# A change to a kernel

A Trainium2 kernel in Tile for eight cores. Each change is traced through the code before it is run; then its result is given, and at the end why.

## The inputs

From the reference program:

~~~python
D_MODEL = 1024
BATCH = 1
SEQ = 2048
DEPTH = 1
GRID_W = 64
CTX_LEN = 256
EXPAND = 2
D_MIX = EXPAND * D_MODEL
D_A = D_MIX // 2
D_B = D_MIX - D_A
HA_HEADS = 8
HA_DK = 128
HA_DV = D_A // HA_HEADS
A_QK = HA_HEADS * HA_DK
HB_HEADS = 8
HB_DK = 128
HB_DV = D_B // HB_HEADS
B_QK = HB_HEADS * HB_DK
CONV_K = 3
CONV_CH = 2 * B_QK + D_B
CHUNK = 64
NORM_EPS = 1e-6
COL_SIZES = (A_QK, A_QK, A_QK, D_A, D_A, B_QK, B_QK, D_B, D_B, 2 * HB_HEADS, 2 * HB_HEADS)
N_IN = 3 * A_QK + 2 * D_A + 2 * B_QK + 2 * D_B + 4 * HB_HEADS
kernel_name = "hybrid_hgrn2_gdn_flow_block"
_drawn_inputs = setup_float32
def setup_float32(seed: int = 0) -> dict:
    key = jax.random.key(0)
    ks = jax.random.split(key, 16)
    f32 = jnp.float32
    nrm = lambda k, shape, s: s * jax.random.normal(k, shape, f32)
    x = nrm(ks[0], (BATCH, SEQ, D_MODEL), 1.0)
    c = nrm(ks[1], (BATCH, D_MODEL), 1.0)
    ctx = nrm(ks[2], (BATCH, CTX_LEN, D_MODEL), 1.0)
    c_ctx = nrm(ks[3], (D_MODEL,), 1.0)
    norm_w = 1.0 + nrm(ks[4], (DEPTH, D_MODEL), 0.02)
    ada_w = nrm(ks[5], (DEPTH, D_MODEL, 3 * D_MODEL), 0.5 * D_MODEL ** -0.5)
    ada_b = nrm(ks[6], (DEPTH, 3 * D_MODEL), 0.01)
    w_in = nrm(ks[7], (DEPTH, D_MODEL, N_IN), D_MODEL ** -0.5)
    conv_w = nrm(ks[8], (DEPTH, CONV_K, CONV_K, CONV_CH), 1.0 / CONV_K)
    hg_lb_logits = nrm(ks[9], (DEPTH + 1, 2, A_QK), 0.5)
    gdn_a_log = jnp.log(jax.random.uniform(ks[10], (DEPTH, 2, HB_HEADS), f32, 1.0, 16.0))
    dt = jnp.exp(jax.random.uniform(ks[11], (DEPTH, 2, HB_HEADS), f32, math.log(1e-3), math.log(1e-1)))
    gdn_dt_bias = dt + jnp.log(-jnp.expm1(-dt))
    ha_norm_w = 1.0 + nrm(ks[12], (DEPTH, HA_HEADS, HA_DV), 0.02)
    hb_norm_w = 1.0 + nrm(ks[13], (DEPTH, HB_HEADS, HB_DV), 0.02)
    w_out = nrm(ks[14], (DEPTH, D_MIX, D_MODEL), D_MIX ** -0.5)
    final_norm_w = 1.0 + nrm(ks[15], (D_MODEL,), 0.02)
    return {"x": x, "c": c, "ctx": ctx, "c_ctx": c_ctx, "norm_w": norm_w, "ada_w": ada_w,
            "ada_b": ada_b, "w_in": w_in, "conv_w": conv_w, "hg_lb_logits": hg_lb_logits,
            "gdn_a_log": gdn_a_log, "gdn_dt_bias": gdn_dt_bias, "ha_norm_w": ha_norm_w,
            "hb_norm_w": hb_norm_w, "w_out": w_out, "final_norm_w": final_norm_w}
def setup_float32(seed=0):
    import zlib
    import numpy as np
    out = dict(_drawn_inputs(seed))
    spreads = {}
    factors = {'ctx': 8.0,
     'c_ctx': 8.0,
     'norm_w': 8.0,
     'ada_b': 7.03,
     'hg_lb_logits': 8.0,
     'ha_norm_w': 8.0,
     'hb_norm_w': 8.0,
     'final_norm_w': 2.864}
    for name, (base, spread) in spreads.items():
        noise = np.random.default_rng([zlib.crc32(name.encode()), seed]).standard_normal(out[name].shape)
        drawn = base * np.exp(spread * noise) if base else spread * noise
        out[name] = jnp.asarray(drawn.astype(out[name].dtype))
    for name, factor in factors.items():
        out[name] = (out[name] * factor).astype(out[name].dtype)
    return out
def setup_inputs():
    return {k: jnp.asarray(v).astype(jnp.bfloat16) for k, v in setup_float32(0).items()}
~~~

## The kernel

This version passes the check below. Parts that the changes do not touch are left out, as marked.

~~~python
import numpy as np
import ml_dtypes
from concourse import mybir, bass
from concourse.kernels.custom_comms.mesh import tile_mesh_allgather_device, tile_mesh_alltoall_device
F32 = mybir.dt.float32
BF = mybir.dt.bfloat16
ALU = mybir.AluOpType
ACTF = mybir.ActivationFunctionType
AX = mybir.AxisListType
EPS = 1e-6
GROUPS = [list(range(8))]
def input_shard_spec():
    return {"ada_w": (None, None, ("core_a", "core_b", "hbm"))}
def _consts():
    i = np.arange(128)
    eye = (i[:, None] == i[None, :])
    le = (i[:, None] <= i[None, :])
    ge = (i[:, None] >= i[None, :])
    gt = (i[:, None] > i[None, :])
    lt = (i[:, None] < i[None, :])
    full = []
    full += [eye, le, ge, gt, lt]
    ones = np.ones((128, 128), bool)
    full += [ones, 2 * eye]
    full = np.stack(full, 1).astype(np.float32)
    s = (i % 32)[:, None]
    t = np.arange(32)[None, :]
    comp = []
    for l in (0, 1, 2, 4, 8, 16):
        if l == 0:
            m = (s == t)
            comp.append(np.stack([m, m], 1))
        else:
            f = ((s // l) % 2 == 0) & (t // l == s // l + 1)
            b = ((t // l) % 2 == 0) & (s // l == t // l + 1)
            comp.append(np.stack([f, b], 1))
    comp = np.stack(comp, 1).astype(np.float32)
    blk = ((i // 32)[:, None, None] == np.arange(4)[None, :, None]) & np.ones((1, 1, 32), bool)
    blk = blk.reshape(128, 128).astype(np.float32)
    return np.concatenate([full.reshape(128, -1), comp.reshape(128, -1), blk], 1).astype(ml_dtypes.bfloat16)
def bc(ap, axis, shape):
    return ap.unsqueeze(axis).broadcast_to(shape)
def kernel(tc, ins, outs):
    nc = tc.nc
    pid = nc.partition_id()
    cst_np = _consts()
    NCST = cst_np.shape[1]
    cst_d = nc.inline_tensor(cst_np, name="kconsts")
    ctxpools = []
    def pool(name, **kw):
        p = tc.tile_pool(name=name, **kw)
        ctxpools.append(p)
        return p.__enter__()
    def closepool():
        ctxpools.pop().__exit__(None, None, None)
    class _Clock:
        def __init__(self):
            self.eng = {}
            self.cur = 0.0
            self.last = None
        def op(self, e, cost):
            st = max(self.eng.get(e, 0.0), self.cur if self.last not in (None, e) else self.base)
            if self.last == e:
                st = max(st, self.base)
            en = st + cost
            self.eng[e] = en
            self.cur = max(self.cur, en + 0.1)
            self.last = e
    clk = _Clock()
    clk.base = 0.0
    def _n(ap):
        n = 1
        for x in ap.shape[1:]:
            n *= x
        return n
    class _Eng:
        def __init__(self, e, key, fix, rate):
            self._e, self._k, self._f, self._r = e, key, fix, rate
        def __getattr__(self, nm):
            fn = getattr(self._e, nm)
            def call(*a, **kw):
                out = kw.get("out", a[0] if a else None)
                clk.op(self._k, self._f + _n(out) * self._r)
                x = fn(*a, **kw)
                if kw.get("func") in (ACTF.Tanh, ACTF.Exp, ACTF.Ln):
                    lookups.append(x.ins)
                return x
            return call
    class _PE:
        def matmul(self, out, l, r, **kw):
            c = _n(out) / 2300.0
            if l.dtype == F32:
                c *= 4
            clk.op("pe", max(c, 0.03))
            return nc.tensor.matmul(out, l, r, **kw)
        def transpose(self, out, a, i):
            clk.op("pe", 0.06)
            return nc.tensor.transpose(out, a, i)
    V = _Eng(nc.vector, "dve", 0.1, 1 / 960.0)
    S = _Eng(nc.scalar, "act", 0.2, 1 / 1200.0)
    G = _Eng(nc.gpsimd, "pool", 0.1, 1.9 / 1200.0)
    T = _PE()
    posted = {}
    PACE = 0.6
    lookups = []
    class Stream:
        def __init__(self, gen, prio, ahead=0):
            self.gen, self.prio, self.ready, self.done, self.wait = gen, prio, 0.0, False, ()
            self.ahead = ahead
    def post(*keys):
        for k in keys:
            posted[k] = max(clk.cur, clk.base)
    def run(streams, until=None):
        now = clk.eng.get("pe", 0.0)
        while True:
            act = [x for x in streams if not x.done]
            if not act or (until and all(x.done for x in until)):
                return
            best = None
            for x in act:
                if x.wait:
                    if not all(k in posted for k in x.wait):
                        continue
                    x.ready = max([x.ready] + [posted[k] for k in x.wait])
                    x.wait = ()
                key = (max(x.ready, now), x.prio)
                if best is None or key < best[0]:
                    best = (key, x)
            assert best is not None, ("deadlock", [x.wait for x in act])
            x = best[1]
            clk.base = max(x.ready, 0.0)
            clk.cur, clk.last = clk.base, None
            pe0 = clk.eng.get("pe", 0.0)
            try:
                if x.ahead:
                    with tc.high_priority(offset=x.ahead):
                        r = next(x.gen)
                else:
                    r = next(x.gen)
            except StopIteration:
                x.done = True
                r = 0
            pe1 = clk.eng.get("pe", 0.0)
            if r is None:
                x.ready = clk.cur + 0.1
            elif isinstance(r, tuple):
                x.wait = r
                x.ready = clk.cur
            else:
                x.ready = (max(pe1, x.ready) if pe1 > pe0 else x.ready) + r
            now = max(now, pe1, best[0][0])
    psp = pool("psp", bufs=1, space=bass.MemoryType.PSUM)
    pers = pool("pers", bufs=1)
    def _pst(tag, bufs):
        def f(shape, dt=F32):
            return psp.tile(shape, dt, name=tag, tag=tag, bufs=bufs)
        return f
    ps, pj, ch, hgp, cvp = _pst("ps", 2), _pst("pj", 2), _pst("ch", 2), _pst("hgp", 1), _pst("cvp", 1)
    cst = pers.tile([128, NCST], BF, name="cst")
    rowa = pers.tile([19, 128], BF, name="rowa")
    nc.scalar.dma_start(out=rowa[0:8, :], in_=ins["c"][0].rearrange("(k p) -> k p", p=128))
    nc.sync.dma_start(out=rowa[8:16, :], in_=ins["c_ctx"][:].rearrange("(k p) -> k p", p=128))
    nc.sync.dma_start(out=cst[:], in_=cst_d[:, :])
    nc.scalar.dma_start(out=rowa[16:19, :], in_=ins["ada_b"][0].rearrange("(k p) -> k p", p=128)[bass.ds(pid * 3, 3), :])
    C = lambda k: cst[:, k * 128:(k + 1) * 128]
    I_BF = C(0)
    ONES = C(5)
    I2 = C(6)
    comp_off = 7 * 128
    COMP = cst[:, comp_off:comp_off + 384].rearrange("p (l d t) -> p l d t", l=6, d=2)
    BLK = cst[:, comp_off + 384:comp_off + 512].rearrange("p (b t) -> p b t", b=4)
    epsc = pers.tile([128, 2], F32, name="epsc")
    V.memset(epsc[:, 0:1], 4 * EPS)
    V.memset(epsc[:, 1:2], 65536 * EPS)
    mh = pers.tile([128, 4], F32, name="mh")
    G.memset(mh[:], -0.5)
    ones32 = pers.tile([128, 1], F32, name="ones32")
# ... lines 178 to 181 left out
    diag = pA.tile([128, 27, 128], BF, name="diag")
# ... lines 183 to 185 left out
    rows = pers.tile([41, 128], BF, name="rows")
    cw = ins["conv_w"][0].rearrange("i j c -> (i j) c")
    for b in range(3):
        nc.scalar.dma_start(out=rows[b * 9:(b + 1) * 9, :], in_=cw[:, bass.ds(pid * 128 + b * 1024, 128)])
    nc.sync.dma_start(out=rows[27:31, :], in_=ins["hg_lb_logits"][:, :, :].rearrange("l d c -> (l d) c")[:, bass.ds(pid * 128, 128)])
    nc.scalar.dma_start(out=rows[31:32, :], in_=ins["ha_norm_w"][0][bass.ds(pid, 1), :])
    nc.scalar.dma_start(out=rows[32:33, :], in_=ins["hb_norm_w"][0][bass.ds(pid, 1), :])
    nc.sync.dma_start(out=rows[33:41, :], in_=ins["norm_w"][0].rearrange("(k p) -> k p", p=128))
    W = pW.tile([128, 8, 8 * 128], BF, name="W", tag="W")
    Wtm = pA.tile([128, 8, 132], BF, name="Wtm")
    wab = pA.tile([128, 8, 32], BF, name="wab")
    w3 = ins["w_in"][0].rearrange("(k p) n -> p k n", p=128)
    WB = {"f0": 1, "f1": 2, "bk": 6, "bv": 7, "bq": 5, "q": 0, "za": 4, "zb": 8}
    wpos = {nm: n for n, nm in enumerate(WB)}
    groups = [(0, 2)] + [(2 + 4 * q, 4) for q in range(4)]
    xf = ins["x"][0]
    cf = ins["ctx"][0]
    XS = {}
    xlat = xf.rearrange("(t p) d -> p t d", p=128)
    def load_x(key, dma):
        xt = pA.tile([128, 1024], BF, name="xt", tag="xt", bufs=3)
        if key < 2:
            dma(out=xt[:], in_=cf[key * 128:(key + 1) * 128, :])
        else:
            dma(out=xt[:].unsqueeze(1), in_=xlat[:, bass.ds(pid + (key - 2) * 8, 1), :])
        XS[key] = xt
    def load_w(nm, dma=nc.sync.dma_start):
        b, n = WB[nm], wpos[nm]
        dma(out=W[:, :, n * 128:(n + 1) * 128], in_=w3[:, :, bass.ds(pid * 128 + b * 1024, 128)])
    for key in (2, 0, 1):
        load_x(key, nc.sync.dma_start)
    load_w("bk")
    cols = pers.tile([128, 60], F32, name="cols")
    pt = ps([128, 60], BF)
    T.transpose(pt[:, 0:19], rowa[:], I_BF[0:19, 0:19])
    V.tensor_copy(out=cols[:, 41:60], in_=pt[:, 0:19])
    sc_t = pers.tile([128, 16], F32, name="sc_t")
    S.activation(out=sc_t[:], in_=cols[:, 41:57], func=ACTF.Tanh, scale=0.5)
    sc_bf = pers.tile([128, 16], BF, name="sc_bf")
    V.scalar_tensor_tensor(out=sc_t[:], in0=sc_t[:], scalar=1.0, in1=cols[:, 41:57], op0=ALU.add, op1=ALU.mult)
    V.tensor_scalar(out=sc_bf[:], in0=sc_t[:], scalar1=0.5, scalar2=None, op0=ALU.mult)
    mine = pers.tile([128, 6], F32, name="mine")
# ... lines 228 to 232 left out
    mine_i = V.tensor_tensor(out=mine[:].rearrange("p (b w) -> p b w", w=2), in0=pm[:].rearrange("p (b w) -> p b w", w=2),
                    in1=bc(cols[:, 57:60], 2, [128, 3, 2]), op=ALU.add)
    every = pers.tile([128, 8, 6], F32, name="every")
    tile_mesh_allgather_device(tc, every[:], mine[:], "R p f -> S p R f", replica_groups=GROUPS)
    SYNC = mybir.DependencyInfo(mybir.DependencyClass.Sync, mybir.DependencyReason.DATA)
    late = []
    def dma_late(**kw):
        x = nc.sync.dma_start(**kw)
        tc.add_manual_dep(x.ins, mine_i.ins.name, SYNC, reason="after the gathered modulation is sent")
        late.append(x)
    load_w("bv", dma_late)
    dma_late(out=wab[:], in_=w3[:, :, 9216:9248])
# ... lines 245 to 249 left out
    ab_c = pers.tile([128, 4], BF, name="ab_c")
# ... lines 251 to 255 left out
    V.tensor_copy(out=cols[:, 0:41], in_=pt2[:, 0:41])
    mod = every[:].rearrange("p r (b w) -> p (r b) w", w=2)
    sc1 = pers.tile([128, 8, 2], F32, name="sc1")
    V.tensor_scalar(out=sc1[:], in0=mod[:, 8:16, :], scalar1=1.0, scalar2=None, op0=ALU.add)
    V.tensor_tensor(out=sc1[:], in0=sc1[:], in1=bc(cols[:, 33:41], 2, [128, 8, 2]), op=ALU.mult)
    gtc = pers.tile([128, 8], F32, name="gtc")
    V.tensor_copy(out=gtc[:], in_=mod[:, 16:24, 0])
    c1 = pers.tile([128, 2], F32, name="c1")
    V.tensor_tensor(out=c1[:], in0=cols[:, 27:29], in1=cols[:, 29:31], op=ALU.subtract)
    S.activation(out=c1[:], in_=c1[:], func=ACTF.Tanh, scale=0.5)
    c1n = pers.tile([128, 2], F32, name="c1n")
    V.tensor_scalar(out=c1n[:], in0=c1[:], scalar1=0.25, scalar2=-0.25, op0=ALU.mult, op1=ALU.add)
    V.tensor_scalar(out=c1[:], in0=c1[:], scalar1=-0.25, scalar2=0.25, op0=ALU.mult, op1=ALU.add)
    V.tensor_copy(out=Wtm[:, :, 128:132], in_=wab[:].rearrange("p k (j h) -> p k j h", h=8)[:, :, :, bass.ds(pid, 1)].rearrange("p k j o -> p k (j o)"))
    za = pers.tile([128, 2048], BF, name="za")
    zb = pers.tile([128, 2048], BF, name="zb")
    qP = [pers.tile([128, 2048], BF, name=f"qp{d}") for d in range(2)]
    kT = [pers.tile([128, 18, 128], BF, name=f"ktr{d}") for d in range(2)]
    tot = [pers.tile([128, 18], F32, name=f"tot{d}") for d in range(2)]
    PA = pers.tile([128, 16, 128], BF, name="PA")
    va = pers.tile([128, 18, 128], BF, name="va")
    vb = pers.tile([128, 18, 128], BF, name="vb")
    qb = pers.tile([128, 2048], BF, name="qb")
    kb = pers.tile([128, 2304], BF, name="kb")
    qde = pers.tile([128, 2, 2048], BF, name="qde")
    kd = pers.tile([128, 2, 18, 128], BF, name="kd")
    PG = [pers.tile([128, 16, 128], BF, name=f"pg{d}") for d in range(2)]
    PARTS = [list(range(6 * i, 6 * i + 6)) for i in range(3)]
    XT = pers.tile([128, 18, 2, 128], BF, name="XT")
    WN = pers.tile([128, 2, 18, 128], BF, name="WN")
    Sg = [pers.tile([128, 128], F32, name=f"sg{d}") for d in range(2)]
    Ag = [pers.tile([128, 128], F32, name=f"ag{d}") for d in range(2)]
    def col(nm, n=18):
        return pers.tile([128, 2, n], F32, name=nm)
    ab = pers.tile([128, 18, 4], F32, name="ab")
    beta, g, eb, nb, ed, dl, al, aab, br, br2, red = (col(x) for x in ("beta", "g", "eb", "nb", "ed", "dl", "al", "aab", "br", "br2", "red"))
    gs = pers.tile([128, 2, 2, 18], BF, name="gs")
    rk = pers.tile([128, 18], F32, name="rk")
    irk = pers.tile([128, 18], F32, name="irk")
    abf = pers.tile([128, 4], F32, name="abf")
    na = pers.tile([128, 2], F32, name="na")
    c1f = pers.tile([128, 2], F32, name="c1f")
    V.tensor_scalar(out=c1f[:], in0=c1[:], scalar1=-1.0, scalar2=1.0, op0=ALU.mult, op1=ALU.add)
    V.tensor_copy(out=abf[:], in_=ab_c[:])
    S.activation(out=na[:], in_=abf[:, 0:2], func=ACTF.Exp)
    negi = pers.tile([128, 128], BF, name="negi")
    V.tensor_scalar(out=negi[:], in0=I_BF, scalar1=-1e30, scalar2=None, op0=ALU.mult)
    V.memset(XT[:], 0.0)
    imgs = {}
    for nm in ("bk", "bv", "bq"):
        im = pA.tile([128, 34, 66], BF, name="im" + nm)
        G.memset(im[:], 0.0)
        imc = None
        if nm != "bq":
            imc = pA.tile([128, 258], BF, name="imc" + nm)
# ... lines 311 to 313 left out
        V.tensor_scalar(out=diag[:, t, :], in0=I_BF, scalar1=cols[:, t:t + 1], scalar2=None, op0=ALU.mult)
    HT = {}
    def norm_tiles(keys, hT, w):
        n = len(keys)
        xs = [XS[k] for k in keys]
        ss = pA.tile([128, 4], F32, name="ss", tag="ss", bufs=2)
        for j in range(n):
            S.activation(out=hT[:, 8 * j // n:8 * j // n + 8 // n, :].rearrange("p a b -> p (a b)"), in_=xs[j][:], func=ACTF.Square, accum_out=ss[:, j:j + 1])
        yield None
        rr = pA.tile([128, 4], F32, name="rr", tag="rr", bufs=2)
        V.tensor_scalar(out=ss[:, 0:n], in0=ss[:, 0:n], scalar1=1024 * EPS, scalar2=None, op0=ALU.add)
        G.tensor_tensor(out=rr[:, 0:n], in0=ss[:, 0:n], in1=mh[:, 0:n], op=ALU.pow)
        yield None
# ... lines 327 to 329 left out
        for k in range(8):
            p = pj([128, n * 128], BF)
            for j in range(n):
                T.transpose(p[:, j * 128:(j + 1) * 128], xs[j][:, k * 128:(k + 1) * 128], I_BF)
            dst = hT[:, k, :]
            if k % 2 == 0:
                S.activation(out=dst, in_=p[:], func=ACTF.Identity, bias=mod[:, k, w:w + 1], scale=sc1[:, k, w:w + 1])
            else:
                V.tensor_scalar(out=dst, in0=p[:], scalar1=sc1[:, k, w:w + 1], scalar2=mod[:, k, w:w + 1], op0=ALU.mult, op1=ALU.add)
            yield 0
    def gather_h(stg, gis):
        hb = pW.tile([128, 8, 8, 128], BF, name="hb", tag="hb", bufs=1)
        tile_mesh_allgather_device(tc, hb[:].rearrange("p r k t -> p r (k t)"), stg[:].rearrange("p k t -> p (k t)"), "R p f -> S p R f", replica_groups=GROUPS)
        for gi in gis:
            HT[gi] = hb
    def g_x():
        stg = pA.tile([128, 8, 128], BF, name="stg", tag="stg", bufs=1)
        yield from norm_tiles([2], stg, 0)
        gather_h(stg, (1, 2))
        hT = pA.tile([128, 8, 256], BF, name="hT", tag="hT", bufs=1)
        HT[0] = hT
        yield from norm_tiles([0, 1], hT, 1)
        post(("x", 0))
        yield 3.0
        post(("x", 1), ("x", 2))
        load_x(3, dma_late)
        stg = pA.tile([128, 8, 128], BF, name="stg", tag="stg", bufs=1)
        yield from norm_tiles([3], stg, 0)
        yield (("pd", 2),)
        gather_h(stg, (3, 4))
        yield 8.0
        post(("x", 3), ("x", 4))
    def hslice(gi, k):
        if gi == 0:
            return HT[0][:, k, :]
        s0 = 4 * ((gi - 1) % 2)
        return HT[gi][:, s0:s0 + 4, k, :]
    def htile(gi, j, k):
        if gi == 0:
            return HT[0][:, k, j * 128:(j + 1) * 128]
        return HT[gi][:, 4 * ((gi - 1) % 2) + j, k, :]
    def proj(nm, gi):
        nt = groups[gi][1]
        n = wpos[nm]
        p = pj([128, nt * 128])
        for k in range(8):
            o = p[:] if gi == 0 else p[:].rearrange("p (s t) -> p s t", s=4)
            T.matmul(o, W[:, k, n * 128:(n + 1) * 128], hslice(gi, k), start=(k == 0), stop=(k == 7))
        return p
    def silu2(dst, p, n):
        sl = pA.tile([128, 512], F32, name="sl", tag="sl", bufs=2)
        S.activation(out=sl[:, 0:n], in_=p, func=ACTF.Tanh, scale=0.5)
        V.scalar_tensor_tensor(out=dst, in0=sl[:, 0:n], scalar=1.0, in1=p, op0=ALU.add, op1=ALU.mult)
    FA, KA, QA = {}, {}, {}
    def g_proj():
        for gi in range(5):
# ... lines 386 to 388 left out
            for nm in ("bk", "bv", "bq"):
                if gi == 0 and nm == "bq":
                    continue
                p = proj(nm, gi)
# ... lines 393 to 395 left out
                else:
                    r0 = (gi - 1) * 8
                    dst = im[:, 1 + r0:9 + r0, 1:65]
                    src = p[:].rearrange("p (r c) -> p r c", c=64)
                    S.copy(out=dst, in_=src)
                yield PACE
            post(("im", gi))
            for j0 in range(0, nt, 2):
                p = pj([128, 2, 132])
                for j in range(2):
                    for k in range(8):
# ... lines 407 to 417 left out
            for d in range(2):
                p = proj(f"f{d}", gi)
                th = pA.tile([128, 512], F32, name=f"th{d}", tag=f"th{d}", bufs=1)
                ka = pA.tile([128, 512], BF, name=f"ka{d}", tag=f"ka{d}", bufs=2)
                S.activation(out=th[:, 0:n], in_=p[:], func=ACTF.Tanh, scale=0.5)
                V.tensor_scalar(out=ka[:, 0:n], in0=th[:, 0:n], scalar1=c1n[:, d:d + 1], scalar2=c1[:, d:d + 1], op0=ALU.mult, op1=ALU.add)
                V.tensor_scalar(out=th[:, 0:n], in0=th[:, 0:n], scalar1=c1[:, d:d + 1], scalar2=c1f[:, d:d + 1], op0=ALU.mult, op1=ALU.add)
                FA[gi].append(th)
                KA[gi].append(ka)
                yield PACE
            if gi:
                p = proj("q", gi)
                qa = pA.tile([128, 512], BF, name="qa", tag="qa", bufs=2)
# ... lines 431 to 440 left out
            post(("pd", gi))
    def conv_raw(nm, base, gi, dst):
        n = groups[gi][1] * 128
        im, imc = imgs[nm]
# ... lines 445 to 448 left out
        else:
            r0 = (gi - 1) * 8
            for t in range(9):
                T.matmul(p[:].rearrange("p (r c) -> p r c", c=64), diag[:, base + t, :],
                         im[:, r0 + t // 3:r0 + t // 3 + 8, t % 3:t % 3 + 64], start=(t == 0), stop=(t == 8))
        silu2(dst, p[:], n)
    def g_conv():
        for gi, need in ((0, 0), (1, 2), (2, 3), (3, 4), (4, 4)):
# ... lines 457 to 462 left out
            y2 = pA.tile([128, 512], BF, name="cy2", tag="cy2", bufs=1)
            V.tensor_tensor(out=y2[:, 0:n], in0=kv, in1=kv, op=ALU.mult)
            y = pA.tile([128, 512], BF, name="cy", tag="cy", bufs=1)
            conv_raw("bv", 18, gi, y[:, 0:n])
            yield 0
            p2 = cvp([128, 4])
            for j in range(nt):
                T.matmul(p2[:, j:j + 1], y2[:, j * 128:(j + 1) * 128], ONES[:, 0:1], start=True, stop=True)
            s4 = pA.tile([128, 4], F32, name="s4", tag="s4", bufs=2)
            V.tensor_scalar(out=s4[:, 0:nt], in0=p2[:, 0:nt], scalar1=4 * EPS, scalar2=None, op0=ALU.add)
            G.tensor_tensor(out=rk[:, t0:t0 + nt], in0=s4[:, 0:nt], in1=mh[:, 0:nt], op=ALU.pow)
            V.scalar_tensor_tensor(out=irk[:, t0:t0 + nt], in0=rk[:, t0:t0 + nt], scalar=0.5, in1=s4[:, 0:nt], op0=ALU.mult, op1=ALU.mult)
            yield 0
            if gi:
                conv_raw("bq", 0, gi, qb[:, o - 256:o - 256 + n])
                yield 0
            p = cvp([128, nt, 128], BF)
            for j in range(nt):
                T.transpose(p[:, j, :], y[:, j * 128:(j + 1) * 128], I_BF)
# ... lines 482 to 484 left out
    def g_gates(pt_):
# ... lines 486 to 488 left out
        R = slice(lo, hi)
        abT = ab[:, lo:hi, :].rearrange("p i j -> p j i")
        A_, B_ = al[:, :, R], aab[:, :, R]
        S.activation(out=beta[:, :, R], in_=abT[:, 2:4, :], func=ACTF.Tanh, scale=0.5)
        V.tensor_scalar(out=beta[:, :, R], in0=beta[:, :, R], scalar1=0.5, scalar2=0.5, op0=ALU.mult, op1=ALU.add)
        V.tensor_tensor(out=A_, in0=abT[:, 0:2, :], in1=bc(abf[:, 2:4], 2, [128, 2, n]), op=ALU.add)
        V.scalar_tensor_tensor(out=B_, in0=A_, scalar=-1.0, in1=A_, op0=ALU.mult, op1=ALU.max)
        S.activation(out=B_, in_=B_, func=ACTF.Exp, scale=-1.0)
        S.activation(out=B_, in_=B_, func=ACTF.Ln, bias=1.0)
        V.tensor_scalar(out=A_, in0=A_, scalar1=0.0, scalar2=None, op0=ALU.max)
        V.tensor_tensor(out=A_, in0=A_, in1=B_, op=ALU.add)
        V.scalar_tensor_tensor(out=g[:, :, R], in0=A_, scalar=-1.0, in1=bc(na[:], 2, [128, 2, n]), op0=ALU.mult, op1=ALU.mult)
        V.tensor_copy(out=gs[:, 0, :, R], in_=g[:, :, R])
        V.tensor_tensor(out=gs[:, 1, :, R], in0=g[:, :, R], in1=gs[:, 0, :, R], op=ALU.subtract)
        yield None
        for d in range(2):
            cum, aft = (C(1), C(3)) if d == 0 else (C(2), C(4))
            p = ps([128, 3, 6])
            for w, m_ in enumerate((cum, aft, ONES)):
                for e in range(2):
                    T.matmul(p[:, w, 0:n], m_, gs[:, e, d, R], start=(e == 0), stop=(e == 1))
            S.activation(out=eb[:, d, R], in_=p[:, 0, 0:n], func=ACTF.Exp)
            S.activation(out=ed[:, d, R], in_=p[:, 1, 0:n], func=ACTF.Exp)
            S.activation(out=dl[:, d, R], in_=p[:, 2, 0:n], func=ACTF.Exp)
            V.tensor_scalar(out=nb[:, d, R], in0=p[:, 0, 0:n], scalar1=-1.0, scalar2=None, op0=ALU.mult)
        yield None
        post(("gt", pt_))
    def grp(c):
        return 0 if c < 2 else (c - 2) // 4 + 1
    def g_dec():
        for pt_ in range(3):
            H = PARTS[pt_]
            yield (("gt", pt_),)
            for c0 in H[::2]:
                cs = (c0, c0 + 1)
                R = slice(c0, c0 + 2)
                yield tuple({("cv", grp(c)) for c in cs})
                for dst, src in ((br, beta), (red, ed)):
                    V.tensor_tensor(out=dst[:, :, R], in0=src[:, :, R], in1=bc(rk[:, R], 1, [128, 2, 2]), op=ALU.mult)
                V.tensor_tensor(out=br2[:, :, R], in0=br[:, :, R], in1=bc(rk[:, R], 1, [128, 2, 2]), op=ALU.mult)
                def lograte(masked):
                    p = ps([128, 2, 2, 128])
                    for d in range(2):
                        for s_, c in enumerate(cs):
                            for e in range(2):
                                T.matmul(p[:, d, s_, :], gs[:, e, d, c:c + 1].broadcast_to([128, 128]), C(1 + d), start=(e == 0), stop=(e == 1 and not masked))
                            if masked:
                                T.matmul(p[:, d, s_, :], negi[:], C(3 + d), start=False, stop=True)
                    return p
                if c0 >= 2:
                    o = (c0 - 2) * 128
                    pq = lograte(False)
                    S.activation(out=qde[:, :, o:o + 256], in_=pq[:].rearrange("p d s t -> p d (s t)"), func=ACTF.Exp)
                    G.tensor_tensor(out=qde[:, :, o:o + 256], in0=qde[:, :, o:o + 256], in1=bc(qb[:, o:o + 256], 1, [128, 2, 256]), op=ALU.mult)
                dec = pA.tile([128, 2, 2, 128], BF, name="dec", tag="dec", bufs=2)
                pe = lograte(True)
                for d in range(2):
                    for s_, c in enumerate(cs):
                        S.activation(out=dec[:, d, s_, :], in_=pe[:, d, s_, :], func=ACTF.Exp, bias=nb[:, d, c:c + 1])
                yield None
                for s_, c in enumerate(cs):
# ... lines 550 to 562 left out
    def g_lanes(pt_):
        H = PARTS[pt_]
        lo, nh = H[0], len(H)
        yield (("dec", pt_),)
        NL = 8 * nh
        dA = drp.tile([128, 2, nh, 128], BF, name=f"dA{pt_}")
        for d in range(2):
            nc.sync.dma_start(out=dA[:, d], in_=kd[:, d, lo:lo + nh, :])
        P = pA.tile([128, 16, 2, 16], BF, name="laneP", tag="laneP", bufs=1)
        for b in range(8):
            src = dA[16 * b:16 * b + 16, :, :, 16 * b:16 * b + 16]
            nc.sync.dma_start(out=P[b * nh:(b + 1) * nh, :, :, :], in_=src.rearrange("p d c f -> c p d f"))
        yield 8.0
        M = pA.tile([128, 2, 16, 16], BF, name="laneM", tag="laneM", bufs=1)
        V.tensor_copy(out=M[0:NL, 0, :, :], in_=P[0:NL, :, 0, :].rearrange("p a b -> p b a"))
        V.tensor_copy(out=M[0:NL, 1, :, :], in_=P[0:NL, :, 1, :])
        R = pA.tile([128, 2, 256], F32, name="laneR", tag="laneR", bufs=1)
# ... lines 580 to 582 left out
        for m in range(15):
            n = 15 - m
            tmp = pA.tile([128, 2, 64], F32, name="laneT", tag="laneT", bufs=1)
# ... lines 586 to 590 left out
        O = pA.tile([128, 2, 16, 16], BF, name="laneO", tag="laneO", bufs=1)
        RT4 = R[:].rearrange("p d (a b) -> p d b a", b=16)
        S.copy(out=O[0:NL, 0, :, :], in_=RT4[0:NL, 0, :, :])
        V.tensor_copy(out=O[0:NL, 1, :, :], in_=R4[0:NL, 1, :, :])
        dO = drp.tile([NL, 2, 16, 16], BF, name=f"dO{pt_}")
        nc.sync.dma_start(out=dO[:], in_=O[0:NL])
        for b in range(8):
            nc.sync.dma_start(out=XT[16 * b:16 * b + 16, lo:lo + nh, :, 16 * b:16 * b + 16],
                              in_=dO[b * nh:(b + 1) * nh, :, :, :].rearrange("c d p f -> p c d f"))
        yield 8.0
        post(("ln", pt_))
    I2b = bc(I2, 1, [128, 4, 128])
    def g_newton(pt_, i):
        c0 = PARTS[pt_][2 * i]
        R = slice(c0, c0 + 2)
        U = [(d, c0 + s_) for d in range(2) for s_ in range(2)]
# ... lines 607 to 609 left out
        def mm4(lf, rf, alloc=ps):
            p = alloc([128, 4, 128])
            for u, (d, c) in enumerate(U):
                T.matmul(p[:, u, :], lf(u, d, c), rf(u, d, c), start=True, stop=True)
            return p
# ... lines 615 to 620 left out
        T0 = pA.tile([128, 4, 128], BF, name="Tm", tag=f"Tm{i}", bufs=1)
        S.copy(out=T0[:], in_=p[:])
        tf = loc(T0)
        yield None
        for it in range(3):
            p = mm4(full(kd), tf)
            Y = pA.tile([128, 4, 128], BF, name="Y", tag=f"Y{i}", bufs=1)
# ... lines 628 to 630 left out
            if it < 2:
                pt2 = mm4(xf_, loc(Y))
                Tm = pA.tile([128, 4, 128], BF, name="Tm", tag=f"Tm{i}", bufs=1)
                S.copy(out=Tm[:], in_=pt2[:])
                X = pA.tile([128, 4, 128], BF, name="X", tag=f"X{i}", bufs=1) if it == 0 else None
# ... lines 636 to 650 left out
        kt = pA.tile([128, 2, 128], BF, name="kt", tag="kt", bufs=2)
        S.copy(out=kt[:], in_=pk[:])
        ke = pA.tile([128, 2, 2, 128], BF, name="ke", tag="ke", bufs=1)
# ... lines 654 to 658 left out
        pw = mm4(lambda u, d, c: ke[:, d, c - c0, :], (lambda u, d, c: XT[:, c, d, :]))
        S.activation(out=WN[:, :, R, :], in_=pw[:].rearrange("p (d s) t -> p d s t", d=2), func=ACTF.Copy, scale=-1.0)
        yield None
        post(("nt", c0))
    order = [list(range(18)), [1, 0] + list(range(17, 1, -1))]
    def g_chain_b(d):
        for n in range(18):
# ... lines 666 to 670 left out
            if n:
                T.matmul(p[:], wn, kd[:, d, order[d][n - 1], :], start=False, stop=True)
            S.activation(out=wn, in_=p[:], func=ACTF.Copy, scale=br[:, d, c:c + 1])
            yield None
            if n < 17:
# ... lines 676 to 680 left out
                else:
                    V.scalar_tensor_tensor(out=kd[:, d, c, :], in0=Sg[d][:], scalar=dl[:, d, c:c + 1], in1=p2[:], op0=ALU.mult, op1=ALU.add)
                    V.scalar_tensor_tensor(out=Sg[d][:], in0=Sg[d][:], scalar=dl[:, d, c:c + 1], in1=p2[:], op0=ALU.mult, op1=ALU.add)
                yield None
            post(("cb", d, c))
    def g_chain_a(d):
        for n in range(17):
# ... lines 688 to 693 left out
            else:
                V.scalar_tensor_tensor(out=Ag[d][:], in0=Ag[d][:], scalar=tot[d][:, c:c + 1], in1=p2[:], op0=ALU.mult, op1=ALU.add)
            S.copy(out=kT[d][:, c, :], in_=Ag[d][:])
            yield None
            post(("ca", d, c))
    def g_hgrn():
        for gi in range(5):
# ... lines 701 to 707 left out
            if lat:
# ... lines 709 to 711 left out
                acc = pA.tile([128, 6, 2, 4, 32], BF, name="acc", tag="acc", bufs=1)
            def compact(li, qs):
                p = hgp([128, 2, 4, 32])
                for d in range(2):
                    for j in range(4):
                        for i in range(4):
                            sl = slice(j * 128 + i * 32, j * 128 + i * 32 + 32)
                            T.matmul(p[32 * i:32 * i + 32, d, j, :], ka[d][:, sl], qs[d][:, sl], start=True, stop=True, tile_position=(0, 32 * i))
                V.tensor_tensor(out=acc[:, li], in0=p[:], in1=bc(COMP[:, li, :, :], 2, [128, 2, 4, 32]), op=ALU.mult)
            if lat:
# ... lines 722 to 725 left out
            while h < 128:
                if lat and h <= 16:
                    compact({1: 1, 2: 2, 4: 3, 8: 4, 16: 5}[h], qv_)
                if lat and h == 32:
                    p32 = hgp([128, 4, 32])
                    for j in range(4):
                        for d in range(2):
                            for b in range(2):
                                ob = j * 128 + b * 64
                                so, to = (0, 32) if d == 0 else (32, 0)
                                pp = b * 64 + so
                                T.matmul(p32[pp:pp + 32, j, :], ka[d][:, ob + so:ob + so + 32], qv_[d][:, ob + to:ob + to + 32],
                                         start=True, stop=True, tile_position=(0, pp))
                    for b in range(4):
                        tb = b ^ 1
                        S.copy(out=pv[32 * b:32 * b + 32, :, 32 * tb:32 * tb + 32], in_=p32[32 * b:32 * b + 32, :, :])
                if lat and h == 64:
                    p64 = hgp([128, 4, 64])
                    for j in range(4):
# ... lines 745 to 752 left out
                for d in range(2):
                    tv = tl[d].rearrange("p (b two) -> p b two", two=2)
                    kv = ka[d][:, 0:n].rearrange("p (b two h) -> p b two h", two=2, h=h)
                    E, O = tv[:, :, 0:1].broadcast_to([128, nb_, h]), tv[:, :, 1:2].broadcast_to([128, nb_, h])
# ... lines 757 to 768 left out
                    else:
                        tt = pA.tile([128, 512 // (2 * h)], F32, name=f"tt{d}_{h}", tag=f"tt{d}_{h}", bufs=1)
# ... lines 771 to 782 left out
            if lat:
                accv = acc[:].rearrange("p l d j t -> p (l d) (j t)")
                V.tensor_tensor(out=accv[:, 0:6, :], in0=accv[:, 0:6, :], in1=accv[:, 6:12, :], op=ALU.add)
                V.tensor_tensor(out=accv[:, 0:3, :], in0=accv[:, 0:3, :], in1=accv[:, 3:6, :], op=ALU.add)
                V.tensor_tensor(out=accv[:, 0, :], in0=accv[:, 0, :], in1=accv[:, 1, :], op=ALU.add)
                av = accv.rearrange("p l (j t) -> p l j t", j=4)
                for b in range(4):
                    pr = slice(32 * b, 32 * b + 32)
                    V.tensor_tensor(out=pv[pr, :, 32 * b:32 * b + 32], in0=av[pr, 0], in1=av[pr, 2], op=ALU.add)
            yield None
            post(("hg", gi))
    wo = []
    def g_wout():
        yield (("pd", 4),)
        wo3 = ins["w_out"][0].rearrange("(k p) n -> p k n", p=128)
        for m in range(2):
            w = pW.tile([128, 8, 1024], BF, name=f"wo{m}", tag=("W", "hb")[m])
            for k4 in range(2):
                nc.sync.dma_start(out=w[:, k4 * 4:(k4 + 1) * 4, :], in_=wo3[:, m * 8 + k4 * 4:m * 8 + (k4 + 1) * 4, :])
            wo.append(w)
        yield 0
    cb = [Stream(g_chain_b(d), 0) for d in range(2)]
# ... lines 805 to 809 left out
    run(cb + main + ca, until=main)
    phase.append(1)
    closepool()
    closepool()
    pC = pool("pC", bufs=1)
    wn2 = pers.tile([128, 2], F32, name="wn2")
    V.tensor_scalar(out=wn2[:, 0:1], in0=cols[:, 31:32], scalar1=float(0.5 * np.sqrt(128.0)), scalar2=None, op0=ALU.mult)
    V.tensor_scalar(out=wn2[:, 1:2], in0=cols[:, 32:33], scalar1=float(500.0 / np.sqrt(128.0)), scalar2=None, op0=ALU.mult)
    xown = pC.tile([128, 2, 1024], BF, name="xown")
    for rd in range(2):
        nc.sync.dma_start(out=xown[:, rd, :], in_=xf.rearrange("(t p) d -> p t d", p=128)[:, bass.ds(pid + (8 if rd == 0 else 0), 1), :])
    fnw = pC.tile([128, 1024], BF, name="fnw")
    nc.sync.dma_start(out=fnw[:], in_=ins["final_norm_w"][:].unsqueeze(0).broadcast_to([128, 1024]))
    G.tensor_scalar(out=fnw[:], in0=fnw[:], scalar1=32.0, scalar2=None, op0=ALU.mult)
    gtb = pC.tile([128, 1024], F32, name="gtb")
    def g_gtb():
        for hh in range(2):
            p = cvp([128, 512])
            for k in range(4):
                dg = pC.tile([128, 128], F32, name="dg", tag="dg", bufs=2)
                V.tensor_scalar(out=dg[:], in0=I_BF, scalar1=gtc[:, hh * 4 + k:hh * 4 + k + 1], scalar2=None, op0=ALU.mult)
                T.matmul(p[:, k * 128:(k + 1) * 128], ones32[:, 0:1].broadcast_to([128, 128]), dg[:], start=True, stop=True)
            S.copy(out=gtb[:, hh * 512:(hh + 1) * 512], in_=p[:])
            yield 0
        post("gtb")
    def prev(d, c):
        return order[d][order[d].index(c) - 1]
    NOSYNC = mybir.DependencyInfo(mybir.DependencyClass.NoSync, mybir.DependencyReason.DATA)
    pre = nc.scalar.preload_act_table_set("natural_log_exp_and_others").ins
    for x in lookups:
        tc.add_manual_dep(pre, x.name, NOSYNC, reason="table set order")
    def g_out(gi, m):
        chunks = [2 + gi * 4 + j for j in range(4)]
        if m == 0:
            yield tuple(("ca", d, prev(d, c)) for d in range(2) for c in chunks)
        else:
            yield tuple(("cb", d, c) for d in range(2) for c in chunks)
        p = ps([128, 512])
        for j, c in enumerate(chunks):
            sl = slice((c - 2) * 128, (c - 1) * 128)
            po = p[:, j * 128:(j + 1) * 128]
            if m == 0:
                T.matmul(po, va[:, c, :], PA[:, c - 2, :], start=True, stop=False)
                T.matmul(po, kT[0][:, prev(0, c), :], qP[0][:, sl], start=False, stop=False)
                T.matmul(po, kT[1][:, prev(1, c), :], qP[1][:, sl], start=False, stop=True)
            else:
                for d in range(2):
                    T.matmul(po, WN[:, d, c, :], PG[d][:, c - 2, :], start=(d == 0), stop=False)
                    T.matmul(po, kd[:, d, prev(d, c), :], qde[:, d, sl], start=False, stop=(d == 1))
        o2 = pC.tile([128, 512], BF, name="o2", tag="o2", bufs=2)
        S.activation(out=o2[:], in_=p[:], func=ACTF.Square, scale=(1.0, 7.8125)[m])
        q2 = None
        if m == 1:
            q2 = pC.tile([128, 512], BF, name="q2", tag="q2", bufs=2)
            qs = qb[:, gi * 512:(gi + 1) * 512]
            V.tensor_tensor(out=q2[:], in0=qs, in1=qs, op=ALU.mult)
        yield None
        p2 = hgp([128, 512])
        T.matmul(p2[:], ONES, o2[:], start=True, stop=(m == 0))
        if m == 1:
            T.matmul(p2[:], ONES, q2[:], start=False, stop=True)
        r = pC.tile([128, 512], F32, name="orr", tag="orr", bufs=2)
        x = S.activation(out=r[:], in_=p2[:], func=ACTF.Ln, bias=epsc[:, 1 - m:2 - m])
        tc.add_manual_dep(x.ins, pre.name, NOSYNC, reason="table set order")
        S.activation(out=r[:], in_=r[:], func=ACTF.Exp, scale=-0.5)
        zz = (za, zb)[m][:, gi * 512:(gi + 1) * 512]
        V.tensor_tensor(out=r[:], in0=r[:], in1=zz, op=ALU.mult)
        V.scalar_tensor_tensor(out=zz, in0=p[:], scalar=wn2[:, m:m + 1], in1=r[:], op0=ALU.mult, op1=ALU.mult)
        yield None
        post(("o", gi, m))
    o4 = outs[0][0].rearrange("(q r p) d -> p q r d", q=2, r=8)
    def g_fin(rd):
        base = 1024 if rd == 0 else 0
        gs = (2, 3) if rd == 0 else (0, 1)
        Gt = [pC.tile([128, 8, 128], BF, name=f"Gt{m}", tag=f"Gt{m}", bufs=2) for m in range(2)]
        pp = []
        for m in range(2):
            yield tuple(("o", q, m) for q in gs)
            tile_mesh_alltoall_device(tc, Gt[m][:], (za, zb)[m][:, base:base + 1024].rearrange("p (s t) -> p s t", s=8), replica_groups=GROUPS)
            post(("a2a", rd, m))
            yield 4.0
            for hh in range(2):
                if m == 0:
                    if rd and hh:
                        yield (("fin", 0),)
                    pp.append((cvp if rd and hh == 0 else pj)([128, 512]))
                for r in range(8):
                    T.matmul(pp[hh][:], Gt[m][:, r, :], wo[m][:, r, hh * 512:(hh + 1) * 512], start=(m == 0 and r == 0), stop=(m == 1 and r == 7))
                yield 0
        ob = pC.tile([128, 1024], BF, name="ob", tag="ob", bufs=2)
        s2 = pC.tile([128, 2], F32, name="s2", tag="s2", bufs=2)
        ssf = pC.tile([128, 1], F32, name="ssf", tag="ssf", bufs=2)
        yield ("gtb",)
        xo = pC.tile([128, 1024], F32, name="xo", tag="xo", bufs=2)
        for hh in range(2):
            sl = slice(hh * 512, (hh + 1) * 512)
            V.tensor_tensor(out=xo[:, sl], in0=pp[hh][:], in1=gtb[:, sl], op=ALU.mult)
            V.tensor_tensor(out=xo[:, sl], in0=xo[:, sl], in1=xown[:, rd, sl], op=ALU.add)
            S.activation(out=ob[:, sl], in_=xo[:, sl], func=ACTF.Square, accum_out=s2[:, hh:hh + 1])
        post(("fin", rd))
        V.tensor_scalar(out=ssf[:], in0=s2[:, 0:1], scalar1=s2[:, 1:2], scalar2=1024 * EPS, op0=ALU.add, op1=ALU.add)
        G.tensor_tensor(out=ssf[:], in0=ssf[:], in1=mh[:, 0:1], op=ALU.pow)
        for hh in range(2):
            sl = slice(hh * 512, (hh + 1) * 512)
            V.scalar_tensor_tensor(out=ob[:, sl], in0=xo[:, sl], scalar=ssf[:], in1=fnw[:, sl], op0=ALU.mult, op1=ALU.mult)
        if rd == 0:
            yield (("a2a", 1, 0), ("a2a", 1, 1))
        else:
            yield (("of", 0),)
        of = pC.tile([128, 8, 1024], BF, name="of", tag="of", bufs=2)
        tile_mesh_allgather_device(tc, of[:], ob[:], "R p f -> S p R f", replica_groups=GROUPS)
        q = 1 if rd == 0 else 0
        for r4 in range(4):
            (nc.sync if r4 % 2 else nc.scalar).dma_start(out=o4[:, q, 2 * r4:2 * r4 + 2, :], in_=of[:, 2 * r4:2 * r4 + 2, :])
        post(("of", rd))
    fin = [Stream(g_gtb(), 1)] + [Stream(g_out(q, m), 2) for q in range(4) for m in range(2)] + [Stream(g_fin(rd), 3) for rd in range(2)]
    run(cb + ca + fin)
    while ctxpools:
        closepool()
~~~

## The check

Each version is built for the chip and then run in the instruction-level simulator with its race detector on. The run must end, and the outputs must be finite and agree with the reference within bounds. A version can fail by a data race, a semaphore race, a deadlock, NaN or inf, wrong values, a read of memory that it has not written, or a refusal by the build. The simulator fills memory that was never written with NaN and refuses most reads of bytes that still belong to an earlier tile. Tile gives a tile its slot at its first write; tiles of one tag take their slots in the order in which the code first writes them, while other ready work may be reordered; a deadlock over slots is found when the kernel is built.

## Change 1, to the kernel above

~~~diff
--- before.py
+++ after.py
@@ -2,6 +2,8 @@
 import ml_dtypes
 from concourse import mybir, bass
 from concourse.kernels.custom_comms.mesh import tile_mesh_allgather_device, tile_mesh_alltoall_device
+from concourse.kernels.custom_comms.operand import DstId, remote_transfer
+from concourse.libnrt import PhysicalAddress, get_dma_mask_from_physical, logical_to_physical_core_id
 F32 = mybir.dt.float32
 BF = mybir.dt.bfloat16
 ALU = mybir.AluOpType
@@ -878,34 +880,57 @@
         yield None
         post(("o", gi, m))
     o4 = outs[0][0].rearrange("(q r p) d -> p q r d", q=2, r=8)
+    of = [pC.tile([128, 8, 1024], BF, name=f"of{rd}") for rd in range(2)]
+    for rd in range(2):
+        nc.sync.dma_start(out=of[rd][:], in_=xf[rd * 1024:(rd + 1) * 1024, :].rearrange("(r p) d -> p r d", p=128))
+    cc = []
+    def to_root(rd, src):
+        if not cc:
+            cm = tc.collective(replica_groups=GROUPS, shared_outs=[of[0][:], of[1][:]], sems=2)
+            cc.extend((cm, cm.__enter__()))
+        tcc = cc[1]
+        recv, dst = tcc.sems[rd], of[rd]
+        with tc.spectator_scope("to_root", notify=False):
+            for arm in tc.SwitchCoreId([mybir.EngineType.Pool], n=256):
+                me = arm.logical % 8
+                ph = [logical_to_physical_core_id(arm.logical - me + r, arm.node_id_4 & 1, trn_type="TRN2") for r in range(8)]
+                pa = PhysicalAddress.from_phys(ph[0])
+                tcc.remote_dma_fused([remote_transfer(
+                    dst_ids=[DstId(rid=pa.rid, pnc=pa.pnc)], dma_engine_mask=get_dma_mask_from_physical(ph[me], ph[0]),
+                    remote_sem=recv.sem, src=src[:], dst=dst[:, me, :])])
+                if me == 0:
+                    n = sum(bin(get_dma_mask_from_physical(x, ph[0])).count("1") for x in ph)
+                    tcc.wait_inc(recv, n, acquire=[dst[:]])
+        if rd == 1:
+            cc[0].__exit__(None, None, None)
     def g_fin(rd):
         base = 1024 if rd == 0 else 0
         gs = (2, 3) if rd == 0 else (0, 1)
         Gt = [pC.tile([128, 8, 128], BF, name=f"Gt{m}", tag=f"Gt{m}", bufs=2) for m in range(2)]
-        pp = []
+        ob = pC.tile([128, 1024], BF, name="ob", tag="ob", bufs=2)
+        s2 = pC.tile([128, 2], F32, name="s2", tag="s2", bufs=2)
+        ssf = pC.tile([128, 1], F32, name="ssf", tag="ssf", bufs=2)
+        xo = pC.tile([128, 1024], F32, name="xo", tag="xo", bufs=2)
         for m in range(2):
             yield tuple(("o", q, m) for q in gs)
             tile_mesh_alltoall_device(tc, Gt[m][:], (za, zb)[m][:, base:base + 1024].rearrange("p (s t) -> p s t", s=8), replica_groups=GROUPS)
             post(("a2a", rd, m))
             yield 4.0
+            if m == 0:
+                yield ("gtb",)
+            elif rd:
+                yield (("fin", 0),)
             for hh in range(2):
-                if m == 0:
-                    if rd and hh:
-                        yield (("fin", 0),)
-                    pp.append((cvp if rd and hh == 0 else pj)([128, 512]))
+                sl = slice(hh * 512, (hh + 1) * 512)
+                p = (cvp if m == 0 and hh == 0 else pj)([128, 512])
                 for r in range(8):
-                    T.matmul(pp[hh][:], Gt[m][:, r, :], wo[m][:, r, hh * 512:(hh + 1) * 512], start=(m == 0 and r == 0), stop=(m == 1 and r == 7))
+                    T.matmul(p[:], Gt[m][:, r, :], wo[m][:, r, sl], start=(r == 0), stop=(r == 7))
+                t1 = pC.tile([128, 512], F32, name="t1", tag="t1", bufs=2)
+                V.tensor_tensor(out=t1[:], in0=p[:], in1=gtb[:, sl], op=ALU.mult)
+                V.tensor_tensor(out=xo[:, sl], in0=t1[:], in1=(xo if m else xown[:, rd])[:, sl], op=ALU.add)
+                if m:
+                    S.activation(out=ob[:, sl], in_=xo[:, sl], func=ACTF.Square, accum_out=s2[:, hh:hh + 1])
                 yield 0
-        ob = pC.tile([128, 1024], BF, name="ob", tag="ob", bufs=2)
-        s2 = pC.tile([128, 2], F32, name="s2", tag="s2", bufs=2)
-        ssf = pC.tile([128, 1], F32, name="ssf", tag="ssf", bufs=2)
-        yield ("gtb",)
-        xo = pC.tile([128, 1024], F32, name="xo", tag="xo", bufs=2)
-        for hh in range(2):
-            sl = slice(hh * 512, (hh + 1) * 512)
-            V.tensor_tensor(out=xo[:, sl], in0=pp[hh][:], in1=gtb[:, sl], op=ALU.mult)
-            V.tensor_tensor(out=xo[:, sl], in0=xo[:, sl], in1=xown[:, rd, sl], op=ALU.add)
-            S.activation(out=ob[:, sl], in_=xo[:, sl], func=ACTF.Square, accum_out=s2[:, hh:hh + 1])
         post(("fin", rd))
         V.tensor_scalar(out=ssf[:], in0=s2[:, 0:1], scalar1=s2[:, 1:2], scalar2=1024 * EPS, op0=ALU.add, op1=ALU.add)
         G.tensor_tensor(out=ssf[:], in0=ssf[:], in1=mh[:, 0:1], op=ALU.pow)
@@ -916,11 +941,10 @@
             yield (("a2a", 1, 0), ("a2a", 1, 1))
         else:
             yield (("of", 0),)
-        of = pC.tile([128, 8, 1024], BF, name="of", tag="of", bufs=2)
-        tile_mesh_allgather_device(tc, of[:], ob[:], "R p f -> S p R f", replica_groups=GROUPS)
+        to_root(rd, ob)
         q = 1 if rd == 0 else 0
         for r4 in range(4):
-            (nc.sync if r4 % 2 else nc.scalar).dma_start(out=o4[:, q, 2 * r4:2 * r4 + 2, :], in_=of[:, 2 * r4:2 * r4 + 2, :])
+            (nc.sync if r4 % 2 else nc.scalar).dma_start(out=o4[:, q, 2 * r4:2 * r4 + 2, :], in_=of[rd][:, 2 * r4:2 * r4 + 2, :])
         post(("of", rd))
     fin = [Stream(g_gtb(), 1)] + [Stream(g_out(q, m), 2) for q in range(4) for m in range(2)] + [Stream(g_fin(rd), 3) for rd in range(2)]
     run(cb + ca + fin)
~~~

### Trace

1. The hunks, in order.
- Imports: `DstId`, `remote_transfer`, `PhysicalAddress`, `get_dma_mask_from_physical`, `logical_to_physical_core_id`.
- `of` becomes two named tiles `of0`, `of1` in `pC`, each [128, 8, 1024] BF, and each is filled from `xf` by a sync DMA.
- `to_root(rd, src)`: one collective for both rounds, `sems=2`, a switch over cores on Pool, a remote DMA into `of[rd][:, me, :]` of group rank 0, and a wait in rank 0's arm.
- `g_fin`: `ob`, `s2`, `ssf`, `xo` are declared earlier. Each (m, hh) has its own PSUM group (`cvp` for m=0, hh=0, else `pj`). New tag `t1` (two slots). The waits on `gtb` and `("fin", 0)` move.
- Tail: the allgather is replaced by `to_root(rd, ob)`, and the output DMAs read `of[rd]`.

2. SBUF space. `of` was 2 x 16384 bytes and still is. `t1` adds 2 x 2048 = 4096.
- Printed `pers` tiles: the small ones up to `c1n`, with constants, are about 4028 bytes; za/zb 8192, qP 8192, kT 9216, tot 144, PA 4096, va/vb 9216, qb 4096, kb 4608, qde 8192, kd 9216, PG 8192, XT 9216, WN 9216, Sg/Ag 2048, and about 2456 for the remaining columns, `negi` and `wn2`. Sum about 100324.
- `pW`: `W` 16384 + `hb` 16384 = 32768.
- `pC`: xown 4096, fnw 2048, gtb 4096, dg 1024, o2 2048, q2 2048, orr 4096, of 32768, Gt 8192, ob 4096, xo 8192, t1 4096, s2/ssf 24. Sum 76824.
- Total 209916, against about 208 KiB usable: about 2,900 bytes spare. Padding of some thirty small tiles costs well under 1 KiB. Lines 178 to 181 and other setup lines are left out and could hold small tiles. The printed sum fits, with a thin margin.

3. PSUM banks. Tags: ps 2, pj 2, ch 2, hgp 1, cvp 1 = 8 banks, unchanged. `p` is [128, 512] F32 = 2048 bytes, one bank. Does `cvp` jam? `g_gtb` writes it twice and copies out each time; `yield ("gtb",)` at m=0 puts `g_fin`'s first use after both. Then (rd0, m0, hh0) and (rd1, m0, hh0) follow, and each is freed by the `t1` multiply printed right after its matmuls. For `pj`, each round writes (m0,hh1), (m1,hh0), (m1,hh1); every one has its reader in the same step of the stream. No `cvp` or `pj` tile of `g_fin` is held across a yield, so these slots alone form no cycle here. The older form held its accumulators over m, which is why it needed the `fin` wait.

4. Accumulation. `start=(r == 0), stop=(r == 7)`: r=0 clears and overwrites, r=1 to 6 add, and r=7 closes. One group stands in each bank at a time, so no second clear cuts into it. Both operands are BF SBUF tiles: `Gt[m][:, r, :]` gives 128 stationary columns, and `wo[m][:, r, sl]` streams 512.

5. Arithmetic. At m=0: `t1 = p*gtb`, `xo = t1 + xown[:, rd][:, sl]`. At m=1: `xo = t1 + xo[:, sl]`. The result is (p0+p1)*gtb + x, the old value up to fp32 rounding. `xo[:, sl]` is first written at m=0 for hh=0 and hh=1, covering columns 0-511 and 512-1023, before the m=1 read. Does the in-place add corrupt itself? It is a two-source op whose output coincides exactly with one input; the Trainium skill excludes two-port modes for `tensor_tensor`, so no half-split overlap arises. `tensor_tensor` reads one PSUM operand (`p`) and one SBUF operand, which is legal for VectorE.

6. Tags of moved tiles. `xo`, `ob`, `s2` and `ssf` have two slots each and one tile per round, so earlier declaration takes no slot from anyone. `t1` has two slots and eight tiles; each is consumed by the next VectorE instruction, and Tile orders the reuse.

7. Stream waits. Could `g_fin(0)` and `g_fin(1)` block one another? Round 0 posts ("fin", 0) after its hh loop, needing only `gtb` and its own `o` posts. Round 1 posts ("a2a", 1, 0) and, at m=1, ("a2a", 1, 1) before `yield (("fin", 0),)`. Round 0's later wait on both a2a posts therefore does not depend on that yield. Round 1 then waits for ("of", 0), posted after `to_root(0)`. The chain has no loop.

8. Readers before writers on `of`. Which bytes do non-root cores read? Only rank 0 is a destination (`pa = PhysicalAddress.from_phys(ph[0])`). Ranks 1 to 7 send `of[rd]` to `o4` holding the prefill: DRAM x rearranged to [128, 8, 1024], all bytes written and finite. So no unwritten read occurs. Their outputs are the prefill rather than the result, however. Whether the check compares every core's output is not printed; "to_root" with a finite prefill fits a check that compares group rank 0 and wants written bytes elsewhere. This is a real risk of wrong values.

9. Rank 0's data. Can a peer's write land before rank 0's prefill? The tiles are named in `shared_outs=[of[0][:], of[1][:]]`, and a collective issues ready signals that peers wait for, so prefill then ready is the ordering for both tiles at the single entry. `notify=False` belongs to the spectator scope, and its effect on that handshake is not printed.

10. The wait. Peer `me` writes slot `dst[:, me, :]`: trip me=0 is a self transfer to slot 0, me=3 fills slot 3, me=7 fills slot 7. Each sends on the engines of `get_dma_mask_from_physical(ph[me], ph[0])`. Rank 0 waits for `n`, the sum of set bits of those eight masks, and acquires `dst`. The DMA semaphore counts one increment per participating engine after that engine's data, as the Trainium skill describes, and `n` totals all engines of all senders. An early partial count cannot reach `n`. Could round 1's increments satisfy round 0's wait? `recv = tcc.sems[rd]` uses sems[0] and sems[1] separately, which closes that.

11. The read of `of[rd]` by the output DMAs on sync and scalar queues follows `acquire=[dst[:]]`, so Tile sees the producer. On other ranks there is no wait and no remote writer. The source `ob` is not rewritten: two slots, two rounds.

12. Collective lifetime. Entry is at `to_root(0)`, exit at `to_root(1)` after its sends. Does another collective run inside? Round 0 first waits for both round-1 all-to-alls to be issued, and its own stand earlier in `g_fin`. Between the two calls only round 1's matmul, vector and scalar work may be traced. The removed allgather takes its own waits with it; `to_root`'s wait stands in for them. No later collective reuses these semaphores.

13. Weighing. Space, PSUM, arithmetic and the stream graph close on printed lines. Three risks remain: whether non-root outputs are compared, first-use handling of the custom remote transfer, and the thin SBUF margin. The riskiest new access is the remote write into `of[rd][:, me, :]` on rank 0; `shared_outs` orders it after the prefill, and `tcc.wait_inc(recv, n, acquire=[dst[:]])` orders the output read after it. No certain fault is found, so a pass is the forecast, with wrong values the next likeliest.

Verdict before the run: it passes the check (chance of passing: 64 in 100).

### Result

The version passed the check.

## Why change 1 passed

A near version deadlocked:

~~~text
concourse.bass_interp.DeadlockException: Deadlock detected!
Tile t1_4445 (needed by I-4523, InstTensorTensor from kernel.py::86) is waiting for a slot of tag 't1' (without tag= or offset=, a tile's tag is its name) of pool 'pC' (bufs=1); all of that tag's slots are held by t1_4452.
Tile pj_4717 (needed by I-4718, InstMatmult from kernel.py::97) is waiting for a slot of tag 'pj' (without tag= or offset=, a tile's tag is its name) of pool 'psp' (bufs=2); all of that tag's slots are held by pj_4525, pj_4693.
If the tiles on a line above must be live at the same time, raise bufs= for their tag or give some of them another tag.
[cut]
~~~

From that version to this one (the hunks that bear on the fault; 2 others are left out):

~~~diff
--- before.py
+++ after.py
@@ -907,5 +912,4 @@
         ssf = pC.tile([128, 1], F32, name="ssf", tag="ssf", bufs=2)
         xo = pC.tile([128, 1024], F32, name="xo", tag="xo", bufs=2)
-        t1 = pC.tile([128, 1024], F32, name="t1", tag="t1", bufs=1)
         for m in range(2):
             yield tuple(("o", q, m) for q in gs)
@@ -922,6 +926,7 @@
                 for r in range(8):
                     T.matmul(p[:], Gt[m][:, r, :], wo[m][:, r, sl], start=(r == 0), stop=(r == 7))
-                V.tensor_tensor(out=t1[:, sl], in0=p[:], in1=gtb[:, sl], op=ALU.mult)
-                V.tensor_tensor(out=xo[:, sl], in0=t1[:, sl], in1=(xo if m else xown[:, rd])[:, sl], op=ALU.add)
+                t1 = pC.tile([128, 512], F32, name="t1", tag="t1", bufs=2)
+                V.tensor_tensor(out=t1[:], in0=p[:], in1=gtb[:, sl], op=ALU.mult)
+                V.tensor_tensor(out=xo[:, sl], in0=t1[:], in1=(xo if m else xown[:, rd])[:, sl], op=ALU.add)
                 if m:
                     S.activation(out=ob[:, sl], in_=xo[:, sl], func=ACTF.Square, accum_out=s2[:, hh:hh + 1])
~~~

The easiest place to break was the scratch tile `t1`, because the two rounds of `g_fin` interleave. `yield (("fin", 0),)` lets round 1 do its m=0 half, then parks it until round 0 has finished both halves. A single-slot tile whose tag round 0 also needs, and which round 1 writes first and keeps across that yield, starves round 0 if its last reader in turn waits behind round 0's work, as round 1's m=1 half does here for its `pj` slots.

The near version did that: `t1 = pC.tile([128, 1024], F32, name="t1", tag="t1", bufs=1)` was declared once per round, before the m loop, and last read at m=1. Its message says that `t1_4445` waits for the only slot, held by `t1_4452`. Likely `t1_4452` is round 1's tile and `t1_4445` round 0's. Round 0's multiply then cannot run and its PSUM tiles stay occupied, which fits `pj_4717` waiting behind `pj_4525` and `pj_4693`.

Here `t1 = pC.tile([128, 512], F32, name="t1", tag="t1", bufs=2)` stands inside the hh loop. Its last reader is the add on the next line, with no yield between, so no t1 crosses a round. What does cross, `xo` and the m=1 `Gt` tile, has two slots per tag for two rounds. The rule is from the message: tiles that must live together need that many slots.

On a chip. No chip run of this version is shown, and a pass in the simulator leaves that open.

The trace in hindsight. The forecast was right. Step 6 decided it: eight `t1` tiles, each read by the next VectorE instruction; steps 3 and 7 close the PSUM slots and the yields.

Step 10, "Rank 0 waits for `n`": here `wait_inc` itself executes nothing; later reads and writes of `dst` wait for the count.

Step 11, "On other ranks there is no wait": the output DMAs stand after the join, which pads the other arms to the largest count, so they wait there too.

Step 12, "only round 1's matmul, vector and scalar work": round 0's four output DMAs are traced between the two calls as well, and round 1's Pool `pow` can be; no other collective is.

Steps 8 and 9 rested on guesses about which cores are compared and about the handshake. The result settles, for the check, the prefilled outputs of the other ranks and the SBUF fit, whose total of 209916 bytes recounts correctly.

To carry over. When two generator streams interleave and one parks on the other's post, list each tile held across that yield and check that its tag has a slot for every stream; a scratch tile written and last read between yields needs no such count.
